# A change to a kernel

A Trainium2 kernel in Tile for eight cores. Each change is traced through the code before it is run; then its result is given, and at the end why.

## The inputs

From the reference program:

~~~python
D_MODEL = 1024
BATCH = 1
SEQ = 256
DEPTH = 2
CHUNK = 64
EPS = 1e-6
HG_HEADS = 4
HG_DK = 128
HG_DV = 128
HG_WIDTH = HG_HEADS * HG_DV
SW_HEADS = 8
KV_HEADS = 2
GROUP = SW_HEADS // KV_HEADS
HEAD_DIM = 64
SW_WIDTH = SW_HEADS * HEAD_DIM
KV_WIDTH = KV_HEADS * HEAD_DIM
WINDOW = 128
W_CHUNKS = WINDOW // CHUNK
IN_WIDTH = 4 * HG_WIDTH + SW_WIDTH + 2 * KV_WIDTH + 2 * D_MODEL
D_FF = 3584
N_EXPERTS = 8
TOP_K = 2
N_DENSE = (DEPTH + 1) // 2
N_MOE = DEPTH // 2
PLE_DIM = 256
kernel_name = "hybrid_hgrn2_swa_moe_trunk"
_drawn_inputs = setup_float32
def setup_float32(seed: int = 0) -> dict:
    key = jax.random.key(0)
    ks = jax.random.split(key, 24)
    f32 = jnp.float32
    def nrm(k, shape, fan_in):
        return jax.random.normal(k, shape, f32) * fan_in ** -0.5
    def gain(k, shape):
        return 1.0 + 0.02 * jax.random.normal(k, shape, f32)
    return {
        "x": jax.random.normal(ks[0], (BATCH, SEQ, D_MODEL), f32),
        "p": jax.random.normal(ks[1], (DEPTH, BATCH, SEQ, PLE_DIM), f32),
        "lb_logits": jax.random.normal(ks[2], (DEPTH, HG_WIDTH), f32),
        "g_mix": gain(ks[3], (DEPTH, D_MODEL)),
        "w_in": nrm(ks[4], (DEPTH, D_MODEL, IN_WIDTH), D_MODEL),
        "q_norm": gain(ks[5], (DEPTH, HEAD_DIM)),
        "k_norm": gain(ks[6], (DEPTH, HEAD_DIM)),
        "sinks": 0.5 * jax.random.normal(ks[7], (DEPTH, SW_HEADS), f32),
        "hgrn_norm": gain(ks[8], (DEPTH, HG_WIDTH)),
        "w_pa": nrm(ks[9], (DEPTH, HG_WIDTH, D_MODEL), HG_WIDTH),
        "w_pb": nrm(ks[10], (DEPTH, SW_WIDTH, D_MODEL), SW_WIDTH),
        "w_o": nrm(ks[11], (DEPTH, D_MODEL, D_MODEL), D_MODEL),
        "g_ffn": gain(ks[12], (DEPTH, D_MODEL)),
        "w_dense_gate": nrm(ks[13], (N_DENSE, D_MODEL, D_FF), D_MODEL),
        "w_dense_up": nrm(ks[14], (N_DENSE, D_MODEL, D_FF), D_MODEL),
        "w_dense_down": nrm(ks[15], (N_DENSE, D_FF, D_MODEL), D_FF),
        "w_router": nrm(ks[16], (N_MOE, D_MODEL, N_EXPERTS), D_MODEL),
        "w_moe_gate": nrm(ks[17], (N_MOE, N_EXPERTS, D_MODEL, D_FF), D_MODEL),
        "w_moe_up": nrm(ks[18], (N_MOE, N_EXPERTS, D_MODEL, D_FF), D_MODEL),
        "w_moe_down": nrm(ks[19], (N_MOE, N_EXPERTS, D_FF, D_MODEL), D_FF),
        "g_ple": gain(ks[20], (DEPTH, D_MODEL)),
        "w_ple_gate": nrm(ks[21], (DEPTH, D_MODEL, D_MODEL), D_MODEL),
        "w_ple_up": nrm(ks[22], (DEPTH, PLE_DIM, D_MODEL), PLE_DIM),
    }
def setup_float32(seed=0):
    import zlib
    import numpy as np
    out = dict(_drawn_inputs(seed))
    spreads = {}
    factors = {'q_norm': 6.389, 'k_norm': 3.697, 'sinks': 8.0, 'g_ple': 8.0}
    for name, (base, spread) in spreads.items():
        noise = np.random.default_rng([zlib.crc32(name.encode()), seed]).standard_normal(out[name].shape)
        drawn = base * np.exp(spread * noise) if base else spread * noise
        out[name] = __import__('jax').numpy.asarray(drawn.astype(out[name].dtype))
    for name, factor in factors.items():
        out[name] = (out[name] * factor).astype(out[name].dtype)
    return out
def setup_inputs():
    return {k: jnp.asarray(v).astype(jnp.bfloat16) for k, v in setup_float32(0).items()}
~~~

## The kernel

This version passes the check below. Parts that the changes do not touch are left out, as marked.

~~~python
import numpy as np
from concourse import mybir
import concourse.bass as bass
A = mybir.AluOpType
AF = mybir.ActivationFunctionType
AX = mybir.AxisListType
BF = mybir.dt.bfloat16
F16 = mybir.dt.float16
F32 = mybir.dt.float32
G8 = [list(range(8))]
ALL = ("core_a", "core_b", "hbm")
HEAD = ("core_a", "core_b")
EPS = 1e-6
CAP = 88
MORE = (256 - CAP + 1) // 2
RING = 27
DEPTH_Q = 6
NSEM = 18
def input_shard_spec():
    return {
        "lb_logits": (None, HEAD),
        "sinks": (None, ALL),
        "hgrn_norm": (None, HEAD),
        "w_pa": (None, None, ALL),
        "w_pb": (None, None, ALL),
        "w_o": (None, None, ALL),
        "g_ffn": (None, ALL),
        "w_dense_gate": (None, None, ALL),
        "w_dense_up": (None, None, ALL),
        "w_dense_down": (None, ALL, None),
        "w_router": (None, ALL, None),
        "w_moe_gate": (None, ALL, None, None),
        "w_moe_up": (None, ALL, None, None),
        "w_moe_down": (None, ALL, None, None),
        "g_ple": (None, ALL),
        "w_ple_gate": (None, None, ALL),
        "w_ple_up": (None, None, ALL),
    }
def _consts():
    t = np.arange(128)
    c = np.zeros((128, 8, 128), np.float16)
    m = np.zeros((128, 8, 128), np.float16)
    for l in range(7):
        h = 64 >> l
        blk = t // (2 * h)
        mid = blk * 2 * h + h
        up = t >= mid
        for tt in range(128):
            if up[tt]:
                c[mid[tt]:tt + 1, l, tt] = 1
            else:
                c[tt + 1:mid[tt], l, tt] = 1
        m[:, l, :] = (blk[:, None] == blk[None, :]) & (~up)[:, None] & up[None, :]
    c[:, 7, :] = t[:, None] <= t[None, :]
    m[:, 7, :] = np.eye(128)
    m *= 0.5
    crev = (t[:, None] > t[None, :]).astype(np.float16)
    tri = (t[:, None] <= t[None, :]).astype(np.float16)
    return c.reshape(128, 1024), m.reshape(128, 1024), np.concatenate([crev, tri, np.ones((128, 128), np.float16), np.eye(128, dtype=np.float16)], 1)
def kernel(tc, ins, outs):
    nc = tc.nc
    V, S, P, T, Y = nc.vector, nc.scalar, nc.gpsimd, nc.tensor, nc.sync
    pid = nc.partition_id()
# ... lines 64 to 67 left out
    with ExitStack() as es:
        cst = es.enter_context(tc.sbuf_pool(name="cst", bufs=1))
# ... lines 70 to 72 left out
        gat = es.enter_context(tc.sbuf_pool(name="gat", bufs=1))
        tmp = es.enter_context(tc.sbuf_pool(name="tmp", bufs=1))
        psp = es.enter_context(tc.psum_pool(name="psp", bufs=8))
        def ps(dt=F32):
            return psp.tile([128, 512 if dt == F32 else 1024], dt, tag="ps", name="ps")
# ... lines 78 to 80 left out
        SYNC = mybir.DependencyInfo(mybir.DependencyClass.Sync, mybir.DependencyReason.DATA)
        def ins_of(i):
            return getattr(i, "ins", i)
        def load(out, in_):
            inst = ins_of(Y.dma_start(out=out, in_=in_))
            if hold[0] is not None:
                tc.add_manual_dep(inst, hold[0].name, SYNC, reason="gate")
            elif len(paced) >= DEPTH_Q:
                tc.add_manual_dep(inst, paced[-DEPTH_Q].name, SYNC, reason="pace")
            paced.append(inst)
            return inst
        def later(t, fn):
            pending.append((t, fn))
        small = []
        def stream(gate, us, extra=0):
            hold[0] = ins_of(gate)
            for _ in range(extra):
                small.pop(0)()
            while pending and us > 0:
                t, fn = pending.pop(0)
                fn()
                us -= t
        NOSYNC = mybir.DependencyInfo(mybir.DependencyClass.NoSync, mybir.DependencyReason.DATA)
        bank_last = {}
        def after(i, prev):
            tc.add_manual_dep(ins_of(i), ins_of(prev).name, NOSYNC, reason="order")
            return i
        def in_bank_order(out, i):
            prev = bank_last.get(out.tensor.name)
            if prev is not None:
                after(i, prev)
            bank_last[out.tensor.name] = i
            return i
        def mm(out, lhsT, rhs, start, stop):
            return in_bank_order(out, T.matmul(out, lhsT, rhs, start=start, stop=stop))
        def tr(out, in_, ident):
            return in_bank_order(out, T.transpose(out, in_, ident))
        def chunk():
            return ring.tile([128, 2048], BF, tag="ring", name="ring")
        xt = gat.tile([128, 2, 1024], BF, tag="part", name="xt")
        Y.dma_start(out=xt[:, 0, :], in_=ins["x"][0, 0:128, :])
        Y.dma_start(out=xt[:, 1, :], in_=ins["x"][0, 128:256, :])
        c_np, m_np, misc_np = _consts()
        misc = cst.tile([128, 512], F16, name="misc")
        S.dma_start(out=misc[:], in_=nc.inline_tensor(misc_np, name="misc_c")[:])
        grow = cst.tile([16, 128], BF, name="grow")
        S.dma_start(out=grow[:], in_=ins["g_mix"][:, :].rearrange("l (k f) -> (l k) f", f=128))
        grow2 = cst.tile([8, 128], BF, name="grow2")
        crev, tri, ones16, id16 = (misc[:, i * 128:(i + 1) * 128] for i in range(4))
        idf = cst.tile([128, 128], F32, name="idf")
        idb = cst.tile([128, 128], BF, name="idb")
        idbi = V.tensor_copy(idb[:], id16)
        onesb = cst.tile([128, 1], BF, name="onesb")
        V.memset(onesb[:], 1.0)
        mhalf = cst.tile([128, 4], F32, name="mhalf")
        V.memset(mhalf[:], -0.5)
        halves = cst.tile([128, 2], F32, name="halves")
        V.memset(halves[:, 0:1], 0.0)
        V.memset(halves[:, 1:2], 1.0)
        epsc = cst.tile([128, 1], F32, name="epsc")
        V.memset(epsc[:], EPS)
        wz = cst.tile([128, 512], F16, name="wz")
        V.memset(wz[:], 0.0)
        dummy = cst.tile([128, 1], F32, name="dummy")
        S.activation(dummy[:], epsc[:], AF.Softplus)
        flag = cst.tile([128, 1], F32, name="flag")
        V.tensor_copy(flag[:], halves[:, bass.ds(half, 1)])
        lbr = cst.tile([128, 2, 128], BF, name="lbr")
        W = [dict(), dict()]
# ... lines 150 to 152 left out
            def sec(nm, width):
                c = chunk()
                d["_" + nm] = c[:, 0:8 * width].rearrange("p (k f) -> p k f", k=8)
                d[nm] = c[:].rearrange("p (k s f) -> p k s f", k=8, s=2) if width == 256 else d["_" + nm]
            def put(nm, a, b, reg, off):
                load(d["_" + nm][:, :, a:b], w[:, :, bass.ds(reg + off, b - a)])
# ... lines 159 to 172 left out
        def load_small(l):
            d = W[l]
            pap = ins["w_pa"][l].rearrange("(k p) f -> p k f", p=128)
            pbp = ins["w_pb"][l].rearrange("(k p) f -> p k f", p=64)
            wop = ins["w_o"][l].rearrange("(k p) f -> p k f", p=128)
            def new(nm, n):
                d[nm] = wsm.tile([128, n, 128], BF, tag=nm, name=f"{nm}{l}")
            return [lambda: (new("pa", 4), load(d["pa"][:], pap)),
                    lambda: (new("pb", 8), load(d["pb"][0:64], pbp)),
                    lambda: (new("wo", 8), load(d["wo"][:], wop))]
        def load_ple(l):
            d = W[l]
            def new(nm, shape):
                d[nm] = wsm.tile([128] + shape, BF, tag=nm, name=f"{nm}{l}")
            return [lambda: (new("p", [2, 256]), load(d["p"][:], ins["p"][l, 0].rearrange("(t p) f -> p t f", p=128))),
                    lambda: (new("pu", [2, 128]), load(d["pu"][:], ins["w_ple_up"][l].rearrange("(k p) f -> p k f", p=128))),
                    lambda: (new("pg", [8, 128]), load(d["pg"][:], ins["w_ple_gate"][l].rearrange("(k p) f -> p k f", p=128)))]
        cmat = cst.tile([128, 1024], F16, name="cmat")
        mask = cst.tile([128, 1024], F16, name="mask")
        qkg_b = cst.tile([128, 2, 2, 64], BF, name="qkg_b")
        snk_b = cst.tile([128, 2, 1], BF, name="snk_b")
        wr_b = cst.tile([128, 8], BF, name="wr_b")
        def load_consts():
            load(cmat[:], nc.inline_tensor(c_np, name="cmat_c")[:])
        def load_consts2():
            load(mask[:], nc.inline_tensor(m_np, name="mask_c")[:])
        for i, nm in enumerate(("g_ffn", "g_ple", "hgrn_norm", "lb_logits")):
            P.dma_start(out=grow2[2 * i:2 * i + 2, :], in_=ins[nm][:, :])
        P.dma_start(out=snk_b[:], in_=ins["sinks"][:, :].partition_broadcast(128))
        P.dma_start(out=wr_b[:], in_=ins["w_router"][0])
        def load_tiny(prev, pool_prev):
            after(S.dma_start(out=qkg_b[:, :, 0, :], in_=ins["q_norm"][:, :].partition_broadcast(128)), prev)
            after(S.dma_start(out=qkg_b[:, :, 1, :], in_=ins["k_norm"][:, :].partition_broadcast(128)), prev)
            after(P.dma_start(out=lbr[:], in_=ins["lb_logits"][:, :].partition_broadcast(128)), pool_prev)
# ... lines 207 to 212 left out
        def load_ff(nm, tl, i):
            src = ins[nm][0].rearrange("(k p) f -> p k f", p=128)
            load(tl[i][:, 0:1792].rearrange("p (k f) -> p k f", k=4), src[:, 4 * i:4 * i + 4, :])
        def load_fd(i):
            load(fd[i][0:112, :].rearrange("p (k f) -> p k f", k=2),
                 ins["w_dense_down"][0].rearrange("(k p) f -> p k f", p=112)[:, 2 * i:2 * i + 2, :])
# ... lines 219 to 233 left out
        def moe_chunk(lst, src, kk):
            c = chunk()
            load(c[:].rearrange("p (k f) -> p k f", k=kk), src)
            lst.append(c)
# ... lines 238 to 246 left out
        xb = [cst.tile([128, 2048], F16, name=f"xb{i}") for i in range(3)]
        sgs = [cst.tile([128, 8, 2], F32, name=f"sgs{i}") for i in range(4)]
        sgm = cst.tile([128, 8, 18], F32, name="sgm")
        cc = es.enter_context(tc.collective(replica_groups=G8, sems=NSEM, shared_outs=[t[:] for t in xb + sgs + [sgm]]))
        free_sems = list(cc.sems)
        turn = [0]
        def next_buf():
            turn[0] += 1
            return xb[(turn[0] - 1) % 3][:].rearrange("p (r f) -> p r f", r=8)
        def send(out, in_, pat="R p f -> S p R f", a2a=False):
            r = free_sems.pop(0)
            inc = cc.remote_dma_broadcast_einops(out, in_, remote_sem=r, **({"rearrange": pat} if a2a else {"repeat": pat}))
            cc.wait_inc(r, inc, acquire=[out])
        def keep_warm(dep, n, prev=None):
            wps = ps()
            for _ in range(n):
                i = mm(wps[:], dep, wz[:], start=True, stop=True)
                if prev is not None:
                    after(i, prev)
        keep_warm(wz[:, 0:128], 6)
        gcol = cst.tile([128, 24], F32, name="gcol")
        lnlb = cst.tile([128, 128], F32, name="lnlb")
        qkg = cst.tile([128, 2, 2, 64], F32, name="qkg")
        snk = cst.tile([128, 2], F32, name="snk")
        wr = cst.tile([128, 8], F32, name="wr")
        ssq = act.tile([128, 2], F32, name="ssq0")
        sqk = tmp.tile([128, 1024], F16, tag="Dq", name="sqk", bufs=1)
        for tt in range(2):
            sqi = S.activation(sqk[:], xt[:, tt, :], AF.Square, accum_out=ssq[:, tt:tt + 1])
        pow_last = [None]
        def rstd_of(ssq_ap, n, width, nm):
            r2 = act.tile([128, 4], F32, tag="rt" + nm, name="rt" + nm)
            pow_last[0] = P.tensor_tensor(r2[:, 0:width], ssq_ap, mhalf[:, 0:width], A.pow)
            return ssq_ap, r2
        def token_diag(rt):
            dg = tmp.tile([128, 2, 128], F16, tag="dg", name="dg")
            for tt in range(2):
                V.tensor_scalar(dg[:, tt, :], id16, rt[:, tt:tt + 1], 32.0, A.mult, A.mult)
            return dg
        def token_bcast(dg):
            bp = ps()
            mm(bp[:, 0:256], ones16, dg[:].rearrange("p t f -> p (t f)"), start=True, stop=True)
            return bp
        def to_rb(bp, prev=None):
            rb = tmp.tile([128, 256], F32, tag="rb", name="rb")
            i = V.tensor_copy(rb[:], bp[:, 0:256])
            if prev is not None:
                after(i, prev)
            return rb
        gcol2 = cst.tile([128, 8], F32, name="gcol2")
        gfh = cst.tile([128, 2], F32, name="gfh")
        gmix1 = cst.tile([128, 1], F32, name="gmix1")
        kab = cst.tile([128, 2, 2], F32, name="kab")
        ghalf = cst.tile([128, 2], F32, name="ghalf")
        def qk_consts(prev):
            for l in range(2):
                after(V.tensor_scalar(qkg[:, l, 0, :], qkg_b[:, l, 0, :], 0.125, None, A.mult), prev)
                after(V.tensor_copy(qkg[:, l, 1, :], qkg_b[:, l, 1, :]), prev)
            after(V.tensor_copy(snk[:], snk_b[:, :, 0]), prev)
            after(V.tensor_copy(idf[:], id16), prev)
        def gain_consts(prev, pe_prev):
            gps2 = ps(BF)
            after(tr(gps2[:, 0:8], grow2[:, :], idb[0:8, 0:8]), pe_prev)
            after(V.tensor_copy(gcol2[:], gps2[:, 0:8]), prev)
            V.tensor_scalar(ghalf[:], gcol2[:, 4:6], -0.5 * 128 ** 0.5, None, A.mult)
            V.tensor_scalar(gfh[:], gcol2[:, 0:2], 0.5, None, A.mult)
            after(V.tensor_copy(gmix1[:], gcol[:, bass.ds(pid + 8, 1)]), prev)
            after(V.tensor_copy(wr[:], wr_b[:]), prev)
        xsl = tmp.tile([128, 2, 128], BF, tag="xsl", name="xsl")
        hT = gat.tile([128, 8, 256], F16, tag="hT", name="hT")
# ... lines 317 to 319 left out
        for tt in range(2):
# ... lines 321 to 339 left out
        scl = (ms, rt, token_diag(rt))
        V.tensor_copy(xsl[:], xt[:, :, bass.ds(pid * 128, 128)])
        pt = ps(BF)
        for tt in range(2):
            lt = after(tr(pt[:, tt * 128:(tt + 1) * 128], xsl[:, tt, :], idb[:]), prev)
        keep_warm(wz[:, 0:128], 3, lt)
        xs = act.tile([128, 256], F32, tag="xr", name="xs0", bufs=3)
        V.tensor_copy(xs[:], pt[:, 0:256])
        def ple_up(l):
            pt = ps(BF)
            for kk in range(2):
                for tt in range(2):
                    tr(pt[:, kk * 256 + tt * 128:kk * 256 + tt * 128 + 128], W[l]["p"][:, tt, kk * 128:(kk + 1) * 128], idb[:])
            pT = tmp.tile([128, 512], BF, tag="pT", name="pT")
            V.tensor_copy(pT[:], pt[:, 0:512])
            pp = ps()
            for kk in range(2):
                if l == 0:
                    mm(pp[:, 0:256], W[l]["pu"][:, kk, :], pT[:, kk * 256:(kk + 1) * 256], start=kk == 0, stop=kk == 1)
            if l == 1:
                for tt in range(2):
                    for kk in range(2):
                        mm(pp[:, tt * 128:(tt + 1) * 128], pT[:, kk * 256 + tt * 128:kk * 256 + tt * 128 + 128], W[l]["pu"][:, kk, :], start=kk == 0, stop=kk == 1)
            pu = act.tile([128, 256], F32, tag="pu", name=f"pu{l}")
            V.tensor_scalar(pu[:], pp[:, 0:256], 0.5, None, A.mult)
            return pu
        st_done = [None]
        def stats_payload(x_sl, width, nm, hxf=None, xs_=1.0):
            sq = tmp.tile([128, 256], BF, tag="sq", name="sq")
# ... lines 369 to 376 left out
            st = act.tile([128, 2 * width], F32, name="st" + nm)
# ... lines 378 to 384 left out
        def norm_gather(x_sl, gc, nm, nload, nwarm=8, data_first=False, xs_=1.0, diag=True):
            pay = act.tile([128, 256], F16, tag="pay", name="pay" + nm, bufs=4)
            done = V.tensor_scalar(pay[:], x_sl, gc, None, A.mult)
            hg = next_buf()
            sg = sgs.pop(0)
            if data_first:
                send(hg, pay[:])
            st = stats_payload(x_sl, 1, nm, xs_=xs_)
            send(sg[:], st[:])
            if not data_first:
                send(hg, pay[:])
            stream(st_done[0], nload)
            keep_warm(pay[:, 0:128], nwarm)
            s2 = act.tile([128, 2], F32, name="s2" + nm)
            V.tensor_reduce(s2[:], sg[:].rearrange("p r c -> p c r"), AX.X, A.add)
            ms, rt = rstd_of(s2[:], 1024, 2, "x")
            return hg, (ms, rt, token_diag(rt) if diag else None)
        def mixer(l, hT, scl, nl, hl):
            w = W[l]
            ms, rt, dg = scl
            nrt = tmp.tile([128, 5], F32, tag="nrt", name="nrt")
# ... lines 406 to 410 left out
            hown = gat.tile([128, 8, 128], F16, tag="hown", name="hown")
# ... lines 412 to 420 left out
            lf = tmp.tile([128, 2, 128], F16, tag="lf", name="lf")
            iv = tmp.tile([128, 2, 128], F16, tag="iv", name="iv")
# ... lines 423 to 425 left out
            else:
                zb = tmp.tile([128, 2, 128], F32, tag="zb", name="zb")
                l1 = tmp.tile([128, 2, 128], F32, tag="l1", name="l1")
# ... lines 429 to 439 left out
            sq2 = tmp.tile([128, 2, 128], F32, tag="sq2", name="sq2")
# ... lines 441 to 446 left out
            D = tmp.tile([128, 8, 128], F16, tag="D", name="D", bufs=1)
# ... lines 448 to 454 left out
            rbo = tmp.tile([128, 128], F32, tag="rbo", name="rbo")
            rboi = V.tensor_copy(rbo[:], bp[:, bass.ds(half * 128, 128)])
            zq = tmp.tile([128, 3, 128], F32, tag="zq", name="zq")
            zqi = V.tensor_tensor(zq[:], qps[:, 0:384].rearrange("p (a f) -> p a f", a=3), rbo[:].unsqueeze(1).broadcast_to([128, 3, 128]), A.mult)
            th = tmp.tile([128, 3, 128], F32, tag="sg", name="sg", bufs=1)
# ... lines 460 to 469 left out
            kd = tmp.tile([128, 128], F32, tag="kd", name="kd")
            tht = after(S.activation(kd[:], rp[:, 0:128], AF.Exp, scale=-1.0), tht)
            kp = tmp.tile([128, 128], F32, tag="kp", name="kp")
            after(S.activation(kp[:], lf[:, 1, :], AF.Exp, scale=-1.0), tht)
            P.tensor_scalar(kp[:], kp[:], -0.5, 0.5, A.mult, A.add)
            kd2 = tmp.tile([128, 128], F16, tag="kd2", name="kd2")
            V.scalar_tensor_tensor(kd2[:], kd[:], flag[:, 0:1], kp[:], A.mult, A.mult)
            spl = mm(rp[:, 128:256], kd2[:], iv[:, 1, :], start=True, stop=True)
            st = tmp.tile([128, 128], F16, tag="st", name="st")
            V.tensor_copy(st[:], rp[:, 128:256])
            ss = tmp.tile([128, 2, 2], F32, tag="ss", name="ss")
            V.tensor_reduce(ss[:].rearrange("p s t -> p t s"), sq2[:].rearrange("p t (s d) -> p t s d", s=2), AX.X, A.add)
            ev = tmp.tile([128, 2, 2], F32, tag="ev", name="ev")
            V.tensor_scalar(ev[:], ms[:, 0:2].unsqueeze(1).broadcast_to([128, 2, 2]), EPS / 1024, None, A.mult)
            V.scalar_tensor_tensor(ev[:], ss[:], 1.0 / 64, ev[:], A.mult, A.add)
            rq = tmp.tile([128, 2, 2], F32, tag="rq", name="rq")
            for s in (1, 0):
                P.tensor_tensor(rq[:, s, :], ev[:, s, :], mhalf[:, 0:2], A.pow)
            qn = tmp.tile([128, 2, 2, 64], F32, tag="qn", name="qn")
# ... lines 489 to 498 left out
            kk = tmp.tile([128, 128], F16, tag="kk", name="kk")
            V.tensor_scalar(kk[:], th[:, 0, :], kab[:, l, 0:1], kab[:, l, 1:2], A.mult, A.add)
            q = tmp.tile([128, 128], F16, tag="q", name="q")
            V.scalar_tensor_tensor(q[:], th[:, 1, :], 1.0, zq[:, 1, :], A.add, A.mult)
            qkT = tmp.tile([64, 512], F32, tag="qkT", name="qkT", bufs=1)
# ... lines 504 to 508 left out
            Dq = tmp.tile([128, 8, 128], F16, tag="Dq", name="Dq", bufs=1)
            Dk = tmp.tile([128, 7, 128], F16, tag="Dk", name="Dk", bufs=1)
            Sm = tmp.tile([128, 1024], F16, tag="Sm", name="Sm", bufs=1)
            op = ps()
            dq_last = [None]
            def levels(b):
                nk = 4 - b
                V.tensor_tensor(Dk[:, 4 * b:4 * b + nk, :], D[:, 4 * b:4 * b + nk, :], kk[:].unsqueeze(1).broadcast_to([128, nk, 128]), A.mult)
                dq_last[0] = V.tensor_tensor(Dq[:, 4 * b:4 * b + 4, :], D[:, 4 * b:4 * b + 4, :], q[:].unsqueeze(1).broadcast_to([128, 4, 128]), A.mult)
                sp = ps()
                for i in range(4):
                    lv = b * 4 + i
                    if lv < 7:
                        mm(sp[:, i * 128:(i + 1) * 128], Dk[:, lv, :], Dq[:, lv, :], start=True, stop=True)
                    else:
                        mm(sp[:, i * 128:(i + 1) * 128], kk[:], q[:], start=True, stop=True)
                return sp
            def masked(b, sp, prev):
                smi = V.tensor_tensor(Sm[:, b * 512:(b + 1) * 512], sp[:], mask[:, b * 512:(b + 1) * 512], A.mult)
                if prev is not None:
                    after(smi, prev)
                for i in range(4):
                    mm(op[:, 0:128], Sm[:, (4 * b + i) * 128:(4 * b + i + 1) * 128], iv[:, 0, :], start=b + i == 0, stop=False)
# ... lines 532 to 544 left out
            mx = tmp.tile([128, 10], F32, tag="mx", name="mx")
# ... lines 546 to 548 left out
            pr = tmp.tile([128, 2, 128], F16, tag="pr", name="pr")
# ... lines 550 to 564 left out
            v3 = tmp.tile([128, 3, 64], F16, tag="v3", name="v3")
# ... lines 566 to 569 left out
            pT = tmp.tile([128, 256], F16, tag="prT", name="prT")
            S.activation(pT[:], pps[:, 0:256], AF.Copy)
            pay = act.tile([128, 256], F16, tag="pay", name=f"ypay{l}", bufs=4)
            sq = tmp.tile([128, 128], F32, tag="osq", name="osq")
            so = tmp.tile([128, 2], F32, tag="so", name="so")
            S.activation(sq[:], op[:, 0:128], AF.Square, accum_out=so[:, 0:1])
            o16 = tmp.tile([128, 128], F16, tag="o16", name="o16")
            o16i = V.tensor_copy(o16[:], op[:, 0:128])
            ro = tmp.tile([128, 1], F32, tag="ro", name="ro")
            V.tensor_scalar(so[:, 1:2], so[:, 0:1], 128 * EPS, None, A.add)
            P.tensor_tensor(ro[:], so[:, 1:2], mhalf[:, 0:1], A.pow)
            gs = tmp.tile([128, 128], F32, tag="gs", name="gs")
# ... lines 582 to 588 left out
            dgo = tmp.tile([128, 128], F16, tag="dgo", name="dgo")
# ... lines 590 to 600 left out
            gt = tmp.tile([128, 2, 256], F32, tag="gt", name="gt", bufs=1)
# ... lines 602 to 613 left out
            m1 = tmp.tile([128, 256], F32, tag="m1", name="m1")
            V.scalar_tensor_tensor(m1[:], gt[:, 0, :], 1.0, pap[:, 0:256], A.add, A.mult)
            m2 = tmp.tile([128, 256], F32, tag="m2", name="m2")
# ... lines 617 to 619 left out
            mp = act.tile([128, 256], F16, tag="pay", name=f"mpay{l}", bufs=4)
# ... lines 621 to 625 left out
            wp = ps()
            add_split(wp[:, 0:256], hl)
            for k in range(8):
                wol = mm(wp[:, 0:256], w["wo"][:, k, :], m_g[:, k, :], start=False, stop=k == 7)
            keep_warm(wz[:, 0:128], 2, wol)
            return wp[:, 0:256]
        def split16(x_sl, f, nm):
            hl = tmp.tile([128, 2, 256], F16, tag="hl", name="hl" + nm)
            V.tensor_scalar(hl[:, 0, :], x_sl, f, None, A.mult)
            V.scalar_tensor_tensor(hl[:, 1, :], x_sl, f, hl[:, 0, :], A.mult, A.subtract)
            return hl
        def add_split(out, hl):
            for i in range(2):
                mm(out, id16, hl[:, i, :], start=i == 0, stop=False)
        def reduce_scatter(part, done, hl, nload, l=None, nwarm=4):
            rx = next_buf()
            send(rx, part[:], "R p S f -> S p R f", a2a=True)
            stream(done, nload)
            pu = None if l is None else ple_up(l)
            keep_warm(part[:, 0, 0:128], nwarm)
            rp = ps()
            add_split(rp[:, 0:256], hl)
            for r in range(8):
                mm(rp[:, 0:256], id16, rx[:, r, :], start=False, stop=r == 7)
            return rp[:, 0:256], pu
        def keep(x_ps, f, nm):
            x = act.tile([128, 256], F32, tag="xr", name="x" + nm, bufs=3)
            V.tensor_scalar(x[:], x_ps, f, None, A.mult)
            return x
        def ple(l, x_ps, pu, nload):
            hT, (_, _, dg) = norm_gather(x_ps, gcol2[:, 2 + l:3 + l], f"ple{l}", nload, nwarm=7)
            x_sl = keep(x_ps, 1.0, f"2_{l}")
            rb = to_rb(token_bcast(dg))
            pp = ps()
            for k in range(8):
                mm(pp[:, 0:256], W[l]["pg"][:, k, :], hT[:, k, :], start=k == 0, stop=k == 7)
            th = tmp.tile([128, 256], F32, tag="th", name="th")
            V.tensor_tensor(th[:], pp[:, 0:256], rb[:], A.mult)
            S.activation(th[:], th[:], AF.Tanh, scale=0.5)
            V.scalar_tensor_tensor(th[:], th[:], 1.0, pu[:], A.add, A.mult)
            xn = act.tile([128, 256], F32, tag="xr", name=f"xn{l}", bufs=3)
            V.tensor_tensor(xn[:], x_sl[:], th[:], A.add)
            return xn
        def ple_out(l, x_ps, pu):
            hT, (_, rt, _) = norm_gather(x_ps, gcol2[:, 2 + l:3 + l], f"ple{l}", 99, nwarm=7, diag=False)
            x_sl = keep(x_ps, 1.0, f"2_{l}")
            xp = ps()
            for tt in range(2):
                tr(xp[:, tt * 128:(tt + 1) * 128], x_sl[:, tt * 128:(tt + 1) * 128], idf[:])
            xT = tmp.tile([128, 2, 128], F32, tag="xT", name="xT")
            V.tensor_copy(xT[:].rearrange("p t f -> p (t f)"), xp[:, 0:256])
            rh = tmp.tile([128, 2], F32, tag="rh", name="rh")
            V.tensor_scalar(rh[:], rt[:, 0:2], 16.0, None, A.mult)
            opay = act.tile([128, 2, 128], BF, name="opay")
            th = tmp.tile([128, 2, 128], F32, tag="th", name="th")
            for tt in range(2):
                pp = ps()
                for k in range(8):
                    mm(pp[:, 0:128], hT[:, k, tt * 128:(tt + 1) * 128], W[l]["pg"][:, k, :], start=k == 0, stop=k == 7)
                S.activation(th[:, tt, :], pp[:, 0:128], AF.Tanh, scale=rh[:, tt:tt + 1])
                V.scalar_tensor_tensor(th[:, tt, :], th[:, tt, :], 1.0, pu[:, tt * 128:(tt + 1) * 128], A.add, A.mult)
                V.tensor_tensor(opay[:, tt, :], xT[:, tt, :], th[:, tt, :], A.add)
            return opay
        wp = mixer(0, hT, scl, (2.9, 3.2), split16(xs[:], 2.0, "a0"))
        hT, (_, _, dg) = norm_gather(wp, gfh[:, 0:1], "ffn0", 14.8, nwarm=5, data_first=True, xs_=0.5)
        x1 = keep(wp, 0.5, "1_0")
        hl = split16(x1[:], 1.0, "b0")
        av = tmp.tile([128, 4, 256], F16, tag="Sm", name="av", bufs=1)
        for m in range(4):
            pgu = ps()
            for s, tl in enumerate((fg, fu)):
                for k in range(8):
                    wv = tl[k // 4][:, 0:1792].rearrange("p (k f) -> p k f", k=4)
                    mm(pgu[0:112, s * 256:(s + 1) * 256], wv[:, k % 4, m * 112:m * 112 + 112], hT[:, k, :], start=k == 0, stop=k == 7)
            if m == 0:
                rb = to_rb(token_bcast(dg))
            th = tmp.tile([128, 256], F32, tag="fth", name="fth")
            gu = tmp.tile([128, 2, 256], F32, tag=("D", "Dq")[m % 2], name="gu", bufs=1)
            V.tensor_tensor(gu[0:112], pgu[0:112, :].rearrange("p (s f) -> p s f", s=2), rb[0:112, :].unsqueeze(1).broadcast_to([112, 2, 256]), A.mult)
            S.activation(th[0:112, :], gu[0:112, 0, :], AF.Tanh, scale=0.5)
            z = tmp.tile([128, 256], F32, tag="fz", name="fz")
# ... lines 707 to 709 left out
        part = gat.tile([128, 8, 256], F16, tag="part", name="part")
        for d in range(0, 8, 2):
            dp = ps()
            for dd in range(2):
                for m in range(4):
                    wv = fd[m // 2][0:112, :].rearrange("p (k f) -> p k f", k=2)
                    mm(dp[:, dd * 256:(dd + 1) * 256], wv[:, m % 2, (d + dd) * 128:(d + dd + 1) * 128], av[0:112, m, :], start=m == 0, stop=m == 3)
            if d % 4:
                done = V.tensor_copy(part[:, d:d + 2, :].rearrange("p a f -> p (a f)"), dp[:])
            else:
                S.activation(part[:, d:d + 2, :].rearrange("p a f -> p (a f)"), dp[:], AF.Copy)
        lbt = cst.tile([128, 1], F32, name="lbt")
        tc.add_manual_dep(ins_of(V.tensor_tensor(lbt[:], gcol2[:, 6:7], gcol2[:, 7:8], A.subtract)), ins_of(done).name,
                          mybir.DependencyInfo(mybir.DependencyClass.NoSync, mybir.DependencyReason.DATA), reason="order")
        S.activation(lbt[:], lbt[:], AF.Tanh, scale=0.5)
        after(V.tensor_tensor(lnlb[:], lbr[:, 0, :], lbr[:, 1, :], A.subtract), done)
        V.tensor_scalar(kab[:, 1, 0:1], lbt[:], -0.25, -0.25, A.mult, A.add)
        V.tensor_scalar(kab[:, 1, 1:2], lbt[:], 0.25, 0.25, A.mult, A.add)
        x2p, pu = reduce_scatter(part, done, hl, 3, 0)
        xn = ple(0, x2p, pu, 4.7)
        hT, scl = norm_gather(xn[:], gmix1[:, 0:1], "mix1", 15.5, nwarm=7)
        wp = mixer(1, hT, scl, (3, 3), split16(xn[:], 2.0, "a1"))
        hxf = tmp.tile([128, 256], F32, tag="hxf", name="hxf")
        V.tensor_scalar(hxf[:], wp, gfh[:, 1:2], None, A.mult)
        st = stats_payload(wp, 9, "moe", hxf, xs_=0.5)
        hx16 = tmp.tile([128, 256], F16, tag="hx16", name="hx16")
        V.tensor_copy(hx16[:], hxf[:])
        pt = ps(F16)
        for tt in range(2):
            tr(pt[:, tt * 128:(tt + 1) * 128], hx16[:, tt * 128:(tt + 1) * 128], id16)
        hpay = act.tile([128, 256], F16, tag="pay", name="hpay", bufs=4)
        done = V.tensor_copy(hpay[:], pt[:, 0:256])
        htm = next_buf()
        sg = sgm
        send(sg[:], st[:])
        send(htm, hpay[:])
        stream(done, 999)
        x1 = keep(wp, 0.5, "1_1")
        hl = split16(x1[:], 1.0, "b1")
        keep_warm(hpay[:, 0:128], 5)
        L = act.tile([128, 2, 9], F32, name="L")
        V.tensor_reduce(L[:].rearrange("p t c -> p (t c)"), sg[:].rearrange("p r c -> p c r"), AX.X, A.add)
        _, rt = rstd_of(L[:, :, 0], 1024, 2, "x")
        m8 = act.tile([128, 2, 8], F32, name="m8")
        for tt in range(2):
            V.max(m8[:, tt, :], L[:, tt, 1:9])
        own = act.tile([128, 2], F32, name="own")
        V.tensor_copy(own[:], L[:, :, bass.ds(pid + 1, 1)].rearrange("p t o -> p (t o)"))
        iota = act.tile([128, CAP], F32, name="iota")
        P.iota(iota[:], pattern=[[1, CAP]], base=1, channel_multiplier=0, allow_small_or_imprecise_dtypes=True)
        sel16 = act.tile([128, 2], F16, name="sel16")
        V.tensor_tensor(sel16[:], own[:], m8[:, :, 1], A.is_ge)
        cp = ps()
        mm(cp[:, 0:2], tri, sel16[:], start=True, stop=False)
        mm(cp[:, 1:2], ones16, sel16[:, 0:1], start=False, stop=True)
        pos = act.tile([128, 2], F32, name="pos")
        V.tensor_tensor(pos[:], sel16[:], cp[:, 0:2], A.mult)
        gate = act.tile([128, 2], F32, name="gate")
        cnt = act.tile([128, 1], mybir.dt.int32, name="cnt")
        def gates(prev):
            dd = act.tile([128, 2], F32, name="dd")
            after(V.tensor_tensor(dd[:], m8[:, :, 1], m8[:, :, 0], A.subtract), prev)
            V.tensor_tensor(dd[:], dd[:], rt[:, 0:2], A.mult)
            w2 = act.tile([128, 2], F32, name="w2")
            S.activation(w2[:], dd[:], AF.Tanh, scale=16.0)
            is1 = act.tile([128, 2], F32, name="is1")
            V.tensor_tensor(is1[:], own[:], m8[:, :, 0], A.is_ge)
            V.tensor_scalar(is1[:], is1[:], 2.0, -1.0, A.mult, A.add)
            V.tensor_tensor(gate[:], is1[:], w2[:], A.mult)
            V.tensor_scalar(gate[:], gate[:], -0.5, 0.5, A.mult, A.add)
            ncp = ps()
            mm(ncp[:, 0:1], ones16, sel16[:, 0:1], start=True, stop=False)
            mm(ncp[:, 0:1], ones16, sel16[:, 1:2], start=False, stop=True)
            V.tensor_copy(cnt[:], ncp[:, 0:1])
        part = gat.tile([128, 8, 256], F16, tag="part", name="part")
        def gather(n):
            Pd = act.tile([128, 2, CAP], F16, tag="Pd", name="Pd")
            for tt in range(2):
                pd = V.tensor_scalar(Pd[:, tt, 0:n], iota[:, 0:n], pos[:, tt:tt + 1], rt[:, tt:tt + 1], A.is_equal, A.mult)
            hs = act.tile([128, 8, CAP], F16, tag="hs", name="hs")
            for b in range(2):
                hp = ps()
                for tt in range(2):
                    for k in range(4):
                        mm(hp[:, k * n:(k + 1) * n], htm[:, b * 4 + k, tt * 128:(tt + 1) * 128], Pd[:, tt, 0:n], start=tt == 0 and k == 0, stop=tt == 1 and k == 3)
                hv, hpv = hs[:, b * 4:b * 4 + 4, 0:n], hp[:, 0:4 * n].rearrange("p (k c) -> p k c", k=4)
                if b:
                    S.activation(hv, hpv, AF.Copy, scale=32.0)
                else:
                    pd = V.tensor_scalar(hv, hpv, 32.0, None, A.mult)
            return hs, pd
        def scatter_weights(n):
            Pg = act.tile([128, 2, CAP], F16, tag="Pg", name="Pg")
            for tt in range(2):
                V.tensor_scalar(Pg[:, tt, 0:n], iota[:, 0:n], pos[:, tt:tt + 1], gate[:, tt:tt + 1], A.is_equal, A.mult)
            pgp = ps(F16)
            for tt in range(2):
                tr(pgp[0:n, tt * 128:(tt + 1) * 128], Pg[:, tt, 0:n], id16)
            PgT = act.tile([CAP, 256], F16, tag="PgT", name="PgT")
            V.tensor_copy(PgT[0:n, :], pgp[0:n, 0:256])
            return PgT
        def swiglu(n, gc, uc, hs, out):
            pg_ = ps()
            pu_ = ps()
            for pt_, c in ((pg_, gc), (pu_, uc)):
                wv = c[:].rearrange("p (k f) -> p k f", k=8)
                for i in range(2):
                    for k in range(8):
                        mm(pt_[:, i * n:(i + 1) * n], wv[:, k, i * 128:(i + 1) * 128], hs[:, k, 0:n], start=k == 0, stop=k == 7)
            th = tmp.tile([128, 2 * CAP], F32, tag="mth", name="mth")
            S.activation(th[:, 0:2 * n], pg_[:, 0:2 * n], AF.Tanh, scale=0.5)
            z = tmp.tile([128, 2 * CAP], F32, tag="mz", name="mz")
            V.scalar_tensor_tensor(z[:, 0:2 * n], th[:, 0:2 * n], 1.0, pg_[:, 0:2 * n], A.add, A.mult)
            two = lambda a: a[:, 0:2 * n].rearrange("p (a c) -> p a c", a=2)
            V.scalar_tensor_tensor(out, two(z), 0.5, two(pu_), A.mult, A.mult)
        def down(n, yp, c, m, first, last):
            wv = c[:].rearrange("p (k f) -> p k f", k=2)
            for i in range(2):
                for hh in range(2):
                    mm(yp[hh][0:n, :], m[:, i, 0:n], wv[:, i, hh * 512:(hh + 1) * 512], start=first and i == 0, stop=last and i == 1)
        def scatter(n, ys, PgT, add):
            for d in range(0, 8, 2):
                dp = ps()
                for q_ in range(2):
                    mm(dp[:, q_ * 256:(q_ + 1) * 256], ys[0:n, (d + q_) * 128:(d + q_ + 1) * 128], PgT[0:n, :], start=True, stop=True)
                pv = part[:, d:d + 2, :].rearrange("p a f -> p (a f)")
                if add:
                    V.tensor_tensor(pv, pv, dp[:], A.add)
                elif d % 4:
                    last = V.tensor_copy(pv, dp[:])
                else:
                    S.activation(pv, dp[:], AF.Copy)
            return None if add else last
        hs, pd = gather(CAP)
        ma = act.tile([128, 28, CAP], F16, tag="ma", name="ma")
        for j in range(14):
            swiglu(CAP, mg[j], mu[j], hs, ma[:, 2 * j:2 * j + 2, :])
            if j == 1:
                gates(pd)
            if j == 2:
                PgT = scatter_weights(CAP)
        pu = ple_up(1)
        yp = [ps(), ps()]
        wps = ps()
        for f in range(28):
            wv = md[f // 2][:].rearrange("p (k f) -> p k f", k=2)
            for d in range(8):
                dl = mm(yp[d // 4][:, (d % 4) * CAP:(d % 4 + 1) * CAP], wv[:, f % 2, d * 128:(d + 1) * 128], ma[:, f, :], start=f == 0 and d % 4 == 0, stop=f == 27 and d % 4 == 3)
            if f % 2 and 11 < f < 27:
                after(mm(wps[:], wz[:, 0:128], wz[:], start=True, stop=True), dl)
        yT = tmp.tile([128, 8, CAP], F16, tag="D", name="yT", bufs=1)
        ys = tmp.tile([128, 1024], F16, tag="Dq", name="ys", bufs=1)
        for b in range(2):
            src, dst = yp[b][:, 0:4 * CAP], yT[:, 4 * b:4 * b + 4, :].rearrange("p a c -> p (a c)")
            if b:
                S.activation(dst, src, AF.Copy)
            else:
                V.tensor_copy(dst, src)
        for b in range(2):
            tp = ps(F16)
            for d in range(4):
                tr(tp[0:CAP, d * 128:(d + 1) * 128], yT[:, 4 * b + d, :], id16)
            if b:
                S.activation(ys[0:CAP, 512:1024], tp[0:CAP, 0:512], AF.Copy)
            else:
                V.tensor_copy(ys[0:CAP, 0:512], tp[0:CAP, 0:512])
        done = scatter(CAP, ys, PgT, False)
        keep_warm(part[:, 0, 0:128], 4)
        n_own = nc.values_load(cnt[0:1, 0:1], min_val=0, max_val=256)
        with tc.If(n_own > CAP):
            acc = gat.tile([128, 1024], F32, tag="hT", name="acc")
            V.tensor_scalar(pos[:], pos[:], -float(CAP), None, A.add)
            with tc.For_i(0, 2, 1):
                hs, _ = gather(MORE)
                PgT = scatter_weights(MORE)
                V.memset(acc[:], 0.0)
                with tc.For_i(0, 14, 1) as j:
                    cs = [chunk() for _ in range(3)]
                    for c, src, kk in ((cs[0], gsrc[:, :, bass.ds(j * 256, 256)], 8), (cs[1], usrc[:, :, bass.ds(j * 256, 256)], 8), (cs[2], dsrc[:, bass.ds(j * 2, 2), :], 2)):
                        Y.dma_start(out=c[:].rearrange("p (k f) -> p k f", k=kk), in_=src)
                    m2 = act.tile([128, 2, CAP], F16, tag="ma", name="m2")
                    swiglu(MORE, cs[0], cs[1], hs, m2[:, :, 0:MORE])
                    yp = [ps(), ps()]
                    down(MORE, yp, cs[2], m2, True, True)
                    for hh in range(2):
                        av2 = acc[0:MORE, hh * 512:(hh + 1) * 512]
                        V.tensor_tensor(av2, av2, yp[hh][0:MORE, :], A.add)
                ys = tmp.tile([128, 1024], F16, tag="Dq", name="ys", bufs=1)
                V.tensor_copy(ys[0:MORE, :], acc[0:MORE, :])
                scatter(MORE, ys, PgT, True)
                V.tensor_scalar(pos[:], pos[:], -float(MORE), None, A.add)
        x2p, _ = reduce_scatter(part, done, hl, 99, None, 5)
        opay = ple_out(1, x2p, pu)
        next_buf()
        og = xb[2][:].bitcast(BF).rearrange("p (t r f) -> p t r f", t=2, r=8)
        for tt, eng in enumerate((Y, S)):
            send(og[:, tt], opay[:, tt, :])
            eng.dma_start(out=outs[0][0, tt * 128:(tt + 1) * 128, :], in_=og[:, tt].rearrange("p r f -> p (r f)"))
~~~

## The check

Each version is built for the chip and then run in the instruction-level simulator with its race detector on. The run must end, and the outputs must be finite and agree with the reference within bounds. A version can fail by a data race, a semaphore race, a deadlock, NaN or inf, wrong values, a read of memory that it has not written, or a refusal by the build. The simulator fills memory that was never written with NaN and refuses most reads of bytes that still belong to an earlier tile. Tile gives a tile its slot at its first write; tiles of one tag take their slots in the order in which the code first writes them, while other ready work may be reordered; a deadlock over slots is found when the kernel is built. The race detector takes semaphore waits and drains, with what follows from them, as order. Queue order serves between TensorE's matmuls and transposes, except in the row-tile case below; on another engine it does not order a compute instruction's write after an earlier compute instruction's read, whatever the distance. It also counts as data races, when nothing orders them, two engines on one PSUM bank and 32-partition quadrant, reads included; two matmuls from different row tiles of one tiling mode into one bank and quadrant; and two Pool instructions in which different Q7 cores both read or both write the same 16 partitions, the cores being counted from each operand's start partition. A wait on an engine's compute instruction covers its earlier compute instructions. Most reads of SBUF or PSUM bytes last written under another tensor's name are refused, padding included.

## Change 1, to the kernel above

~~~diff
--- before.py
+++ after.py
@@ -15,7 +15,7 @@
 MORE = (256 - CAP + 1) // 2
 RING = 27
 DEPTH_Q = 6
-NSEM = 18
+NSEM = 20
 def input_shard_spec():
     return {
         "lb_logits": (None, HEAD),
@@ -117,7 +117,8 @@
             return in_bank_order(out, T.transpose(out, in_, ident))
         def chunk():
             return ring.tile([128, 2048], BF, tag="ring", name="ring")
-        xt = gat.tile([128, 2, 1024], BF, tag="part", name="xt")
+        pbuf = cst.tile([128, 2048], F16, name="pbuf")
+        xt = pbuf[:].bitcast(BF).rearrange("p (t f) -> p t f", t=2)
         Y.dma_start(out=xt[:, 0, :], in_=ins["x"][0, 0:128, :])
         Y.dma_start(out=xt[:, 1, :], in_=ins["x"][0, 128:256, :])
         c_np, m_np, misc_np = _consts()
@@ -247,7 +248,7 @@
         xb = [cst.tile([128, 2048], F16, name=f"xb{i}") for i in range(3)]
         sgs = [cst.tile([128, 8, 2], F32, name=f"sgs{i}") for i in range(4)]
         sgm = cst.tile([128, 8, 18], F32, name="sgm")
-        cc = es.enter_context(tc.collective(replica_groups=G8, sems=NSEM, shared_outs=[t[:] for t in xb + sgs + [sgm]]))
+        cc = es.enter_context(tc.collective(replica_groups=G8, sems=NSEM, shared_outs=[t[:] for t in xb + sgs + [sgm, pbuf]]))
         free_sems = list(cc.sems)
         turn = [0]
         def next_buf():
@@ -637,12 +638,12 @@
         def add_split(out, hl):
             for i in range(2):
                 mm(out, id16, hl[:, i, :], start=i == 0, stop=False)
-        def reduce_scatter(part, done, hl, nload, l=None, nwarm=4):
+        def reduce_scatter(part, done, hl, nload, l):
             rx = next_buf()
-            send(rx, part[:], "R p S f -> S p R f", a2a=True)
+            send(rx, part, "R p S f -> S p R f", a2a=True)
             stream(done, nload)
-            pu = None if l is None else ple_up(l)
-            keep_warm(part[:, 0, 0:128], nwarm)
+            pu = ple_up(l)
+            keep_warm(part[:, 0, 0:128], 4)
             rp = ps()
             add_split(rp[:, 0:256], hl)
             for r in range(8):
@@ -707,7 +708,7 @@
             P.tensor_tensor(z[0:112, :], gu[0:112, 0, :], gu[0:112, 1, :], A.mult)
             V.tensor_scalar(th[0:112, :], th[0:112, :], 0.5, 0.5, A.mult, A.add)
             V.tensor_tensor(av[0:112, m, :], th[0:112, :], z[0:112, :], A.mult)
-        part = gat.tile([128, 8, 256], F16, tag="part", name="part")
+        part = pbuf[:].rearrange("p (d f) -> p d f", d=8)
         for d in range(0, 8, 2):
             dp = ps()
             for dd in range(2):
@@ -727,7 +728,7 @@
         V.tensor_scalar(kab[:, 1, 1:2], lbt[:], 0.25, 0.25, A.mult, A.add)
         x2p, pu = reduce_scatter(part, done, hl, 3, 0)
         xn = ple(0, x2p, pu, 4.7)
-        hT, scl = norm_gather(xn[:], gmix1[:, 0:1], "mix1", 15.5, nwarm=7)
+        hT, scl = norm_gather(xn[:], gmix1[:, 0:1], "mix1", 15.5, nwarm=10)
         wp = mixer(1, hT, scl, (3, 3), split16(xn[:], 2.0, "a1"))
         hxf = tmp.tile([128, 256], F32, tag="hxf", name="hxf")
         V.tensor_scalar(hxf[:], wp, gfh[:, 1:2], None, A.mult)
@@ -765,7 +766,7 @@
         pos = act.tile([128, 2], F32, name="pos")
         V.tensor_tensor(pos[:], sel16[:], cp[:, 0:2], A.mult)
         gate = act.tile([128, 2], F32, name="gate")
-        cnt = act.tile([128, 1], mybir.dt.int32, name="cnt")
+        cnt = act.tile([128, 2], mybir.dt.int32, name="cnt")
         def gates(prev):
             dd = act.tile([128, 2], F32, name="dd")
             after(V.tensor_tensor(dd[:], m8[:, :, 1], m8[:, :, 0], A.subtract), prev)
@@ -777,11 +778,16 @@
             V.tensor_scalar(is1[:], is1[:], 2.0, -1.0, A.mult, A.add)
             V.tensor_tensor(gate[:], is1[:], w2[:], A.mult)
             V.tensor_scalar(gate[:], gate[:], -0.5, 0.5, A.mult, A.add)
+            sel8 = act.tile([128, 2, 8], F16, name="sel8")
+            for tt in range(2):
+                V.tensor_scalar(sel8[:, tt, :], L[:, tt, 1:9], m8[:, tt, 1:2], None, A.is_ge)
             ncp = ps()
-            mm(ncp[:, 0:1], ones16, sel16[:, 0:1], start=True, stop=False)
-            mm(ncp[:, 0:1], ones16, sel16[:, 1:2], start=False, stop=True)
-            V.tensor_copy(cnt[:], ncp[:, 0:1])
-        part = gat.tile([128, 8, 256], F16, tag="part", name="part")
+            for tt in range(2):
+                mm(ncp[:, 0:8], ones16, sel8[:, tt, :], start=tt == 0, stop=tt == 1)
+            V.tensor_copy(cnt[:, 0:1], ncp[:, bass.ds(pid, 1)])
+            fullest = act.tile([128, 1], F32, name="fullest")
+            V.tensor_reduce(fullest[:], ncp[:, 0:8], AX.X, A.max)
+            V.tensor_copy(cnt[:, 1:2], fullest[:])
         def gather(n):
             Pd = act.tile([128, 2, CAP], F16, tag="Pd", name="Pd")
             for tt in range(2):
@@ -798,14 +804,16 @@
                 else:
                     pd = V.tensor_scalar(hv, hpv, 32.0, None, A.mult)
             return hs, pd
-        def scatter_weights(n):
+        def scatter_weights(n, clear=False):
             Pg = act.tile([128, 2, CAP], F16, tag="Pg", name="Pg")
             for tt in range(2):
                 V.tensor_scalar(Pg[:, tt, 0:n], iota[:, 0:n], pos[:, tt:tt + 1], gate[:, tt:tt + 1], A.is_equal, A.mult)
             pgp = ps(F16)
             for tt in range(2):
                 tr(pgp[0:n, tt * 128:(tt + 1) * 128], Pg[:, tt, 0:n], id16)
-            PgT = act.tile([CAP, 256], F16, tag="PgT", name="PgT")
+            PgT = act.tile([128, 256], F16, tag="PgT", name="PgT")
+            if clear:
+                P.memset(PgT[:], 0.0)
             V.tensor_copy(PgT[0:n, :], pgp[0:n, 0:256])
             return PgT
         def swiglu(n, gc, uc, hs, out):
@@ -827,19 +835,16 @@
             for i in range(2):
                 for hh in range(2):
                     mm(yp[hh][0:n, :], m[:, i, 0:n], wv[:, i, hh * 512:(hh + 1) * 512], start=first and i == 0, stop=last and i == 1)
-        def scatter(n, ys, PgT, add):
+        def scatter(n, ys, PgT):
             for d in range(0, 8, 2):
                 dp = ps()
                 for q_ in range(2):
                     mm(dp[:, q_ * 256:(q_ + 1) * 256], ys[0:n, (d + q_) * 128:(d + q_ + 1) * 128], PgT[0:n, :], start=True, stop=True)
-                pv = part[:, d:d + 2, :].rearrange("p a f -> p (a f)")
-                if add:
-                    V.tensor_tensor(pv, pv, dp[:], A.add)
-                elif d % 4:
-                    last = V.tensor_copy(pv, dp[:])
-                else:
-                    S.activation(pv, dp[:], AF.Copy)
-            return None if add else last
+                pv = more[:, d:d + 2, :].rearrange("p a f -> p (a f)")
+                V.tensor_tensor(pv, pv, dp[:], A.add)
+        pgall = xb[1][:].rearrange("p (r f) -> p r f", r=8)
+        more = gat.tile([128, 8, 256], F16, tag="hT", name="more")
+        P.memset(more[:], 0.0)
         hs, pd = gather(CAP)
         ma = act.tile([128, 28, CAP], F16, tag="ma", name="ma")
         for j in range(14):
@@ -847,7 +852,8 @@
             if j == 1:
                 gates(pd)
             if j == 2:
-                PgT = scatter_weights(CAP)
+                PgT = scatter_weights(CAP, True)
+                send(pgall, PgT[:])
         pu = ple_up(1)
         yp = [ps(), ps()]
         wps = ps()
@@ -859,6 +865,7 @@
                 after(mm(wps[:], wz[:, 0:128], wz[:], start=True, stop=True), dl)
         yT = tmp.tile([128, 8, CAP], F16, tag="D", name="yT", bufs=1)
         ys = tmp.tile([128, 1024], F16, tag="Dq", name="ys", bufs=1)
+        P.memset(ys[64:128, :], 0.0)
         for b in range(2):
             src, dst = yp[b][:, 0:4 * CAP], yT[:, 4 * b:4 * b + 4, :].rearrange("p a c -> p (a c)")
             if b:
@@ -873,16 +880,18 @@
                 S.activation(ys[0:CAP, 512:1024], tp[0:CAP, 0:512], AF.Copy)
             else:
                 V.tensor_copy(ys[0:CAP, 0:512], tp[0:CAP, 0:512])
-        done = scatter(CAP, ys, PgT, False)
-        keep_warm(part[:, 0, 0:128], 4)
+        rx = xb[0][:, 0:1024].rearrange("p (r f) -> p r f", r=8)
+        send(rx, ys[:].rearrange("p (s f) -> p s f", s=8), "R p S f -> S p R f", a2a=True)
+        keep_warm(yT[:].rearrange("p a c -> p (a c)")[:, 0:128], 3)
         n_own = nc.values_load(cnt[0:1, 0:1], min_val=0, max_val=256)
+        n_max = nc.values_load(cnt[0:1, 1:2], min_val=0, max_val=256)
         with tc.If(n_own > CAP):
-            acc = gat.tile([128, 1024], F32, tag="hT", name="acc")
+            acc = chunk()[:].bitcast(F32)
             V.tensor_scalar(pos[:], pos[:], -float(CAP), None, A.add)
             with tc.For_i(0, 2, 1):
                 hs, _ = gather(MORE)
                 PgT = scatter_weights(MORE)
-                V.memset(acc[:], 0.0)
+                V.memset(acc, 0.0)
                 with tc.For_i(0, 14, 1) as j:
                     cs = [chunk() for _ in range(3)]
                     for c, src, kk in ((cs[0], gsrc[:, :, bass.ds(j * 256, 256)], 8), (cs[1], usrc[:, :, bass.ds(j * 256, 256)], 8), (cs[2], dsrc[:, bass.ds(j * 2, 2), :], 2)):
@@ -894,14 +903,28 @@
                     for hh in range(2):
                         av2 = acc[0:MORE, hh * 512:(hh + 1) * 512]
                         V.tensor_tensor(av2, av2, yp[hh][0:MORE, :], A.add)
-                ys = tmp.tile([128, 1024], F16, tag="Dq", name="ys", bufs=1)
-                V.tensor_copy(ys[0:MORE, :], acc[0:MORE, :])
-                scatter(MORE, ys, PgT, True)
+                ys2 = tmp.tile([128, 1024], F16, tag="D", name="ys2", bufs=1)
+                V.tensor_copy(ys2[0:MORE, :], acc[0:MORE, :])
+                scatter(MORE, ys2, PgT)
                 V.tensor_scalar(pos[:], pos[:], -float(MORE), None, A.add)
-        x2p, _ = reduce_scatter(part, done, hl, 99, None, 5)
+        rxm = pbuf[:].rearrange("p (r f) -> p r f", r=8)
+        send(rxm, more[:], "R p S f -> S p R f", a2a=True)
+        with tc.If(n_max > CAP):
+            mp = ps()
+            for r in range(8):
+                mm(mp[:, 0:256], id16, rxm[:, r, :], start=r == 0, stop=r == 7)
+            V.tensor_tensor(x1[:], x1[:], mp[:, 0:256], A.add)
+            V.tensor_copy(hl[:, 0, :], x1[:])
+            V.tensor_tensor(hl[:, 1, :], x1[:], hl[:, 0, :], A.subtract)
+        keep_warm(wz[:, 0:128], 3)
+        rp = ps()
+        add_split(rp[:, 0:256], hl)
+        for r in range(8):
+            mm(rp[:, 0:256], rx[0:CAP, r, :], pgall[0:CAP, r, :], start=False, stop=r == 7)
+        x2p = rp[:, 0:256]
+        turn[0] += 2
         opay = ple_out(1, x2p, pu)
-        next_buf()
-        og = xb[2][:].bitcast(BF).rearrange("p (t r f) -> p t r f", t=2, r=8)
+        og = xb[0][:].bitcast(BF).rearrange("p (t r f) -> p t r f", t=2, r=8)
         for tt, eng in enumerate((Y, S)):
             send(og[:, tt], opay[:, tt, :])
             eng.dma_start(out=outs[0][0, tt * 128:(tt + 1) * 128, :], in_=og[:, tt].rearrange("p r f -> p (r f)"))
~~~

### Trace

1. Diff in order.
 - NSEM goes from 18 to 20.
 - `pbuf` (cst, [128,2048] F16, 4096 B) replaces tag "part" of gat. It is xt as BF, then layer-0 `part`, then `rxm`, and it joins shared_outs.
 - reduce_scatter takes `part` as an access pattern and is called once; mix1 warms with 10 matmuls.
 - `cnt` has two columns; `sel8` and `fullest` are new; `ncp` uses columns 0:8.
 - PgT has 128 rows, with an optional Pool memset, and is sent to `pgall` (xb1).
 - `scatter` adds into `more` (gat, tag hT), which Pool zeroes.
 - `ys` rows 64:128 are zeroed by Pool, and ys is sent to `rx` (xb0, first half).
 - acc is a ring chunk; ys2 has tag D.
 - `rxm` is sent; a second If folds it into x1 and hl; rp sums rx × pgall over K = 88.
 - turn += 2; og is in xb0.

2. Semaphores. Printed sends outside the mixers were ffn0 2, scatter0 1, ple0 2, mix1 2, moe 2, scatter1 1, ple1 2 and out 2, which is 14. The mixers' sends are left out; 18 fits two each. Now one goes and three arrive, so 20. `free_sems.pop(0)` does not run dry.

3. Space. pbuf adds 4096 B to cst and gat loses 4096 B. `more`, hT and the old acc are all 4096 B. ys2 is 2048 B, as is D. Only sel8 and fullest grow, by tens of bytes.

4. Is pbuf read under another name? xt, part and rxm are views of one tensor by bitcast and rearrange, so the name stays pbuf. xt is loaded by two DMAs over both halves, and all eight slices of `part` are copied before its send. acc is likewise a view of a ring tile, and `V.memset(acc, 0.0)` writes all 1024 F32 values before the first add.

5. Buffer turns. Nine next_buf calls end with htm in xb2, which is consistent with the old `og` in xb[2]. `turn[0] += 2` gives 11, and ple_out's call makes 12, index 11 % 3 = 2: xb2. Can a peer's hg overwrite htm while an overflowing core still gathers with MORE? The peer's payload comes from rp. With n_max > 88 that follows `mm(mp[:, 0:256], id16, rxm[:, r, :], ...)`, and rxm leaves the overflowing core after its If. Every core computes n_max from the same L, so the chain holds.

6. xb1: m_g was read by the wo matmuls, and each core's sg payload derives from wp. A peer sends PgT only after `pos`, made from all sgm parts. xb0: y was read before the mixer payload that wp needs, so rx lands later. og enters xb0 after hg has arrived from everyone, hence after each core's rp read its rx. pbuf: layer-0 part reads precede many full exchanges, and the rxm send stands behind a branch on cnt, itself derived from sgm.

7. Counts. `sel8` compares L[:, tt, 1:9] with m8's second value, a [128,1] F32 scalar. Two matmuls fill ncp[:, 0:8]. Column pid gives n_own, matching L's pid + 1 in `own`. `tensor_reduce` max takes PSUM to F32, then a copy makes int32. All legal, and both columns are written before values_load.

8. Arithmetic. rx[c, r, f] holds core r's ys row c at this core's features. rx[0:88].T @ pgall[0:88] is the old scatter product, summed over r. add_split opens the bank with start=True and the last r stops. K = 88 and K = 128 both begin at row 0 and exceed 64 rows, so no second row tile appears. In the overflow path MORE = 84, two trips cover 88 + 168 = 256, and hl is rebuilt from x1 + mp.

9. Are sent rows written? PgT is zeroed on 128 rows and then copied on 0:88. ys rows 64:128 are zeroed, and rows 0:88 are then written by V and S in halves. Every byte has a writer, and the overlap at rows 64:88 is a data dependence for Tile.

10. Deadlock over slots or cores? acc takes one ring slot of 27 and cs three, after the expert chunks' readers. ys2 waits for yT, whose transposes and warm matmuls stand before the If. rx and pgall leave every core before its If, and nothing inside waits for rxm except the second If, behind the sends. Closed.

11. Pool neighbours. The new Pool memsets are `P.memset(more[:], 0.0)`, `P.memset(PgT[:], 0.0)` and `P.memset(ys[64:128, :], 0.0)`. Cores are counted from the operand's start. In the first two, core 4 writes partitions 64–79; in the third, core 0 writes 64–79 and cores 1 to 3 write 80–127. Different cores thus write the same 16-partition groups, which the check counts as a race unless ordered, although the bytes differ.

12. Is there a wait between them? The Trainium skill's GPSIMD page states that consecutive Pool instructions are no barrier between cores: a core starts the next as soon as its own share is done. The ys memset needs the Dq slot, last used by mixer 1's Dq and read by PE there; that wait is older than these memsets. more needs the hT slot, free since layer 0. PgT's memset reads nothing. All three are ready before PgT's V copy, so Pool may take them back to back. Without a wait, core 0 finishes 2048 elements of `more` and its share of PgT, then writes partition 64 while core 4 may be behind.

13. Could the PgT send order them? If sends issue on Pool, that send waits for the V copy, which waits for the PgT memset. The issuing engine is not printed, and the ys memset carries no `after`, so it may be taken ahead of the send. No printed line closes this.

14. Weighing. Semaphore count, buffer turns, cross-core reuse, shapes and arithmetic hold. The one open place is the ys memset at start partition 64, beside Pool memsets at start 0, with no printed wait between. Whether Tile adds one, or the sends' queue supplies it, is not visible. The forecast is a data race there, with moderate confidence.

Verdict before the run: it fails with a data race (chance of passing: 47 in 100).

### Result

The version passed the check.

## Why change 1 passed

A near version was refused by the build:

~~~text
AssertionError: matmul output partition dimension mismatch: expected 88 (lhsT free dimension), but got 128
~~~

From that version to this one:

~~~diff
--- before.py
+++ after.py
@@ -883,5 +883,5 @@
         rx = xb[0][:, 0:1024].rearrange("p (r f) -> p r f", r=8)
         send(rx, ys[:].rearrange("p (s f) -> p s f", s=8), "R p S f -> S p R f", a2a=True)
-        keep_warm(yT[:, 0, :], 3)
+        keep_warm(yT[:].rearrange("p a c -> p (a c)")[:, 0:128], 3)
         n_own = nc.values_load(cnt[0:1, 0:1], min_val=0, max_val=256)
         n_max = nc.values_load(cnt[0:1, 1:2], min_val=0, max_val=256)
~~~

The place tied to a run is the added `keep_warm` before `values_load`. `keep_warm` runs `mm(wps[:], dep, wz[:], ...)`, with `wps` of shape [128, 512]. The rule comes from the message: a matmul's output partitions must equal lhsT's free dimension. `yT` is [128, 8, CAP] with CAP = 88. The near version's `yT[:, 0, :]` therefore offered 88 columns against 128 partitions, and the build refused it.

`yT[:].rearrange("p a c -> p (a c)")[:, 0:128]` flattens 8 × 88 = 704 columns and takes 128. These are all of slice 0 and 40 columns of slice 1. The copy for b = 0 writes columns 0:352 under the same name, so they are written before the read. Both operands are F16.

The trace's doubt, `P.memset(ys[64:128, :], 0.0)` beside memsets starting at partition 0, drew no race report in this run. `send(pgall, PgT[:])` needs the V copy, which needs the PgT memset. If that send holds its place on Pool's queue, the ys memset comes after the PgT memset. No run isolates this (not run). The simulator pass does not prove the order on a chip.

The trace in hindsight. Steps 12 to 14 carried the wrong forecast. Step 12 said "Pool may take them back to back", and step 13 "No printed line closes this". The hazard of different cores on partitions 64–127 is real on trn2, but an order that was not visible was treated as missing. The printed order places the `more` memset, the PgT memset, its V copy and `send(pgall, PgT[:])` all before the ys memset. That chain reaches the ys memset only if the send stays ahead of it on Pool's queue, and the engine of the send is not printed.

Step 10 mentioned "warm matmuls" without checking the operand. Comparing `wps[:]`, 128 partitions, with the 128-column slice would have closed that place before the run.

Step 3 left out that `cnt` grows by 4 bytes per partition, which changes nothing. The recounts hold: 14 − 1 + 3 + 4 = 20 sends, taking the assumed two in each mixer, and 88 + 2 × 84 = 256 rows.

To carry over. When a change gives a full-height matmul a new lhsT, compare lhsT's free size with the output's partitions, especially where a tile's inner dimension is a capacity such as 88 rather than 128.
